# A change to a kernel

A Trainium2 kernel in Tile. Each change is traced through the code before it is run; then its result is given, and at the end why.

## The reference

~~~python
import jax, jax.numpy as jnp
from jax import lax
import numpy as np
D_MODEL = 1024
BATCH = 1
SEQ = 2048
DEPTH = 2
CHUNK = 64
PLE_DIM = 256
N_A = DEPTH // 2
N_B = DEPTH - N_A
POOL_WINDOWS = (2, 4, 8, 16)
N_POOL_GROUPS = len(POOL_WINDOWS)
POOL_GROUP_DIM = D_MODEL // N_POOL_GROUPS
POOL_WMAX = max(POOL_WINDOWS)
SB_HEADS = 16
SB_HEAD_DIM = D_MODEL // SB_HEADS
SB_SCALE = SB_HEAD_DIM ** -0.5
Q_BLOCK = 128
EPS = 1e-6
kernel_name = "yoco_pool_stickbreaking_hybrid"
def rms_norm(x, g):
    xf = x.astype(jnp.float32)
    y = xf * lax.rsqrt(jnp.mean(xf * xf, axis=-1, keepdims=True) + EPS)
    return (y * g.astype(jnp.float32)).astype(x.dtype)
def pool_mixer(h, w_in, w_group, scale, w_out):
    B, S, _ = h.shape
    u, z = jnp.split(h @ w_in, 2, axis=-1)
    u = u.reshape(B, S, N_POOL_GROUPS, POOL_GROUP_DIM)
    uf = u.astype(jnp.float32)
    cs = jnp.cumsum(uf, axis=1)
    cs_ext = jnp.pad(cs, ((0, 0), (POOL_WMAX, 0), (0, 0), (0, 0)))
    pos1 = jnp.arange(1, S + 1)
    means = []
    for g, w in enumerate(POOL_WINDOWS):
        lo = cs_ext[:, POOL_WMAX - w: POOL_WMAX - w + S, g]
        cnt = jnp.minimum(pos1, w).astype(jnp.float32)[None, :, None]
        means.append((cs[:, :, g] - lo) / cnt)
    pooled = (jnp.stack(means, axis=2) - uf).astype(h.dtype)
    mixed = jnp.einsum('bsgc,gcd->bsgd', pooled, w_group).reshape(B, S, D_MODEL) * scale
    return (mixed * jax.nn.silu(z)) @ w_out
def split_heads(t):
    B, S, _ = t.shape
    return t.reshape(B, S, SB_HEADS, SB_HEAD_DIM).transpose(0, 2, 1, 3)
def stick_breaking_attention(q, k, v):
    S = q.shape[2]
    outs = []
    for blk in range(S // Q_BLOCK):
        t0 = blk * Q_BLOCK
        L = t0 + Q_BLOCK
        logits = jnp.einsum('bhtd,bhsd->bhts', q[:, :, t0:L], k[:, :, :L]).astype(jnp.float32) * SB_SCALE
        t_idx = t0 + jnp.arange(Q_BLOCK)[:, None]
        s_idx = jnp.arange(L)[None, :]
        mask = s_idx < t_idx
        log_keep = jnp.where(mask, jax.nn.log_sigmoid(-logits), 0.0)
        later = lax.cumsum(log_keep, axis=log_keep.ndim - 1, reverse=True) - log_keep
        log_a = jax.nn.log_sigmoid(logits) + later
        a = jnp.where(mask, jnp.exp(log_a), 0.0)
        outs.append(jnp.einsum('bhts,bhsd->bhtd', a.astype(v.dtype), v[:, :, :L]))
    return jnp.concatenate(outs, axis=2)
def setup_inputs(seed: int = 0) -> dict:
    key = jax.random.key(seed)
    ks = jax.random.split(key, 20)
    D, C = D_MODEL, POOL_GROUP_DIM
    f32 = jnp.float32
    def nrm(k, shape, fan_in, gain=1.0):
        return jax.random.normal(k, shape, f32) * (gain * fan_in ** -0.5)
    def gain(k, shape):
        return 1.0 + 0.05 * jax.random.normal(k, shape, f32)
    return {
        "x": jax.random.normal(ks[0], (BATCH, SEQ, D), f32),
        "p": jax.random.normal(ks[1], (DEPTH, BATCH, SEQ, PLE_DIM), f32),
        "a_norm": gain(ks[2], (N_A, D)),
        "a_w_in": nrm(ks[3], (N_A, D, 2 * D), D),
        "a_w_group": nrm(ks[4], (N_A, N_POOL_GROUPS, C, C), C),
        "a_scale": gain(ks[5], (N_A, D)),
        "a_w_out": nrm(ks[6], (N_A, D, D), D, 0.5),
        "kv_norm": gain(ks[7], (D,)),
        "w_kv": nrm(ks[8], (D, 2 * D), D),
        "k_norm": gain(ks[9], (SB_HEAD_DIM,)),
        "b_norm": gain(ks[10], (N_B, D)),
        "b_w_in": nrm(ks[11], (N_B, D, 2 * D), D),
        "b_q_norm": gain(ks[12], (N_B, SB_HEAD_DIM)),
        "b_w_out": nrm(ks[13], (N_B, D, D), D, 0.5),
        "ple_w": nrm(ks[14], (DEPTH, PLE_DIM, D), PLE_DIM, 0.5),
        "ple_gate_w": nrm(ks[15], (DEPTH, D, D), D),
    }
def reference(x, p, a_norm, a_w_in, a_w_group, a_scale, a_w_out, kv_norm, w_kv, k_norm,
              b_norm, b_w_in, b_q_norm, b_w_out, ple_w, ple_gate_w):
    B, S, _ = x.shape
    k_sh = v_sh = None
    for i in range(DEPTH):
        if i < N_A:
            h = rms_norm(x, a_norm[i])
            x = x + pool_mixer(h, a_w_in[i], a_w_group[i], a_scale[i], a_w_out[i])
        else:
            j = i - N_A
            if j == 0:
                kv_in = rms_norm(x, kv_norm)
                k_all, v_all = jnp.split(kv_in @ w_kv, 2, axis=-1)
                k_sh = rms_norm(split_heads(k_all), k_norm)
                v_sh = split_heads(v_all)
            h = rms_norm(x, b_norm[j])
            q, z = jnp.split(h @ b_w_in[j], 2, axis=-1)
            q = rms_norm(split_heads(q), b_q_norm[j])
            o = stick_breaking_attention(q, k_sh, v_sh)
            o = o.transpose(0, 2, 1, 3).reshape(B, S, D_MODEL)
            x = x + (o * jax.nn.silu(z)) @ b_w_out[j]
        x = x + (p[i] @ ple_w[i]) * jax.nn.sigmoid(x @ ple_gate_w[i])
    return x
_drawn_inputs = setup_inputs
def setup_inputs(seed=0):
    import zlib
    import numpy as np
    out = dict(_drawn_inputs(seed))
    spreads = {}
    factors = {'a_norm': 3.169,
     'a_scale': 4.426,
     'kv_norm': 6.002,
     'k_norm': 8.0,
     'b_norm': 5.954,
     'b_q_norm': 8.0}
    for name, (base, spread) in spreads.items():
        noise = np.random.default_rng([zlib.crc32(name.encode()), seed]).standard_normal(out[name].shape)
        drawn = base * np.exp(spread * noise) if base else spread * noise
        out[name] = __import__('jax').numpy.asarray(drawn.astype(out[name].dtype))
    for name, factor in factors.items():
        out[name] = (out[name] * factor).astype(out[name].dtype)
    return out
~~~

## The kernel

This version passes the check below.

~~~python
import heapq
from collections import deque
from contextlib import ExitStack
import concourse.bass as bass
import concourse.tile as tile
from concourse import mybir
from concourse._compat import with_exitstack
from concourse.masks import make_identity
F32 = mybir.dt.float32
F32R = mybir.dt.float32r
AF = mybir.ActivationFunctionType
ALU = mybir.AluOpType
AX = mybir.AxisListType
P = 128
D = 1024
S = 2048
KT = D // P
NH = 16
HD = 64
W5 = 512
WB = 256
NSUB = S // W5
EPS = 1e-6
WIN = (2, 4, 8, 16)
HALO = 16
UNITS = 9
LAG_T, LAG_G = 3, 4
def f(ap):
    return ap.bitcast(F32)
@with_exitstack
def trunk_kernel(ctx, tc, x, p, a_norm, wu_t, wz_a, w_group, a_scale, a_w_out, kv_norm, w_kv,
                 k_norm, b_norm, b_w_q, b_w_z, b_q_norm, b_w_out, ple_a, ple_b, gate_a, gate_b, out):
    nc = tc.nc
    V, A, G = nc.vector, nc.scalar, nc.gpsimd
    state = {"solo": True, "boot": True, "hold": False, "turn": 0, "lo": 0}
    class T:
        @staticmethod
        def matmul(*a, **k):
            return held_in_order(nc.tensor.matmul(*a, **k))
        @staticmethod
        def transpose(*a, **k):
            return held_in_order(nc.tensor.transpose(*a, **k))
    def held_in_order(ins):
        return tc.keep_in_program_order(ins) if state["hold"] else ins
    waiting = []
    time = {"now": 0, "seq": 0}
    def after(n, do):
        heapq.heappush(waiting, (time["now"] + n, time["seq"], do))
        time["seq"] += 1
    def store(n, **k):
        after(n, lambda: nc.sync.dma_start(**k))
    def pass_time(n=1):
        time["now"] += n
        while waiting and waiting[0][0] <= time["now"]:
            heapq.heappop(waiting)[2]()
    def timed(gen):
        for _ in gen:
            pass_time()
            yield
    cp = ctx.enter_context(tc.tile_pool(name="cp", bufs=1))
    dram = ctx.enter_context(tc.tile_pool(name="dram", bufs=1, space=bass.MemoryType.DRAM))
    ident = cp.tile([P, P], F32, name="ident")
    make_identity(nc, ident)
    ones = cp.tile([P, 1], F32, name="ones")
    V.memset(ones, 1.0)
    floor = cp.tile([P, W5], F32, name="floor")
    V.memset(floor, 0.0)
    G.affine_select(out=floor[:, W5 - P :], in_=floor[:, W5 - P :], pattern=[[-1, P]], compare_op=ALU.is_gt,
                    fill=1.0, base=0, channel_multiplier=1)
    neghalf = cp.tile([P, 8], F32, name="neghalf")
    V.memset(neghalf, -0.5)
    rcnt = cp.tile([P, 4, HALO], F32, name="rcnt")
    for g, w in enumerate(WIN):
        V.memset(rcnt[:, g, :], 1.0 / w)
        for i in range(w - 1):
            V.memset(rcnt[:, g, i : i + 1], 1.0 / (i + 1))
    g_a = cp.tile([P, KT], F32, name="g_a")
    gains = cp.tile([P, 3 * KT], F32, name="gains")
    g_s, g_b, g_kv = (gains[:, i * KT : (i + 1) * KT] for i in range(3))
    gqk = cp.tile([P, 1], F32, name="gqk")
    gs = cp.tile([P, 2], F32, name="gs")
    halo = [[cp.tile([P, HALO], F32, name=f"halo{o}_{i}") for i in range(2)] for o in range(KT)]
    for o in range(KT):
        V.memset(halo[o][0], 0.0)
    def scratch(name, shape):
        return dram.tile(shape, F32, name=name)
    x2d = [[scratch(f"x2d{s}_{o}", [P, W5]) for o in range(KT)] for s in range(NSUB)]
    zd = [[scratch(f"zd{s}_{o}", [P, W5]) for o in range(KT)] for s in range(NSUB)]
    od = [[scratch(f"od{s}_{o}", [P, 2, W5]) for o in range(KT)] for s in range(NSUB)]
    qd = [[scratch(f"qd{s}_{h}", [2, HD, W5]) for h in range(NH)] for s in range(NSUB)]
    kd = [[scratch(f"kd{s}_{h}", [2, HD, W5]) for h in range(NH)] for s in range(NSUB)]
    vd = [[scratch(f"vd{s}_{b}", [8, P, 4, P]) for b in range(2)] for s in range(NSUB)]
    ve = [[scratch(f"ve{s}_{b}", [4, W5]) for b in range(2)] for s in range(NSUB)]
    pool = ctx.enter_context(tc.tile_pool(name="pool", bufs=2))
    psum = ctx.enter_context(tc.tile_pool(name="psum", bufs=2, space=bass.MemoryType.PSUM))
    def flat(tag, bufs, dt=F32):
        return lambda nm, dt=dt: pool.tile([P, W5], dt, tag=tag, name=nm, bufs=bufs)
    io = flat("io", 4)
    tmp_ = lambda nm: pool.tile([P, HALO + W5], F32, tag="tmp", name=nm, bufs=6)
    tmp = lambda nm: tmp_(nm)[:, 0:W5]
    row = flat("row", 6)
    keyt = flat("kk", 2, F32R)
    valt = flat("vv", 3, F32R)
    qryt = flat("q", 4, F32R)
    ppt = flat("pp", 9)
    pair = lambda nm: pool.tile([P, 2, W5], F32R, tag="act", name=nm, bufs=16)
    t4 = lambda nm: pool.tile([P, 2, W5], F32R, tag="t4", name=nm, bufs=3)
    att = lambda nm: pool.tile([P, 2, W5], F32R, tag="at", name=nm, bufs=3)
    def bank(tag, nm):
        return psum.tile([P, W5], F32, tag=tag, name=nm)
    def dense():
        if not state["solo"]:
            return bank("psd", "psd")
        state["turn"] += 1
        return bank(("psd", "psl", "pso")[state["turn"] % 3], "psd")
    def turned():
        return bank("psa", "pst").rearrange("q (j t) -> q j t", j=4)
    def rsqrt_mean(out_ap, ss, n, tag):
        w = ss.shape[-1]
        ms = pool.tile([P, w], F32, tag=tag + "ms", name="ms")
        G.tensor_scalar(out=ms, in0=ss, scalar1=1.0 / n, scalar2=EPS, op0=ALU.mult, op1=ALU.add)
        G.tensor_tensor(out=out_ap, in0=ms, in1=neghalf[:, 0:w], op=ALU.pow)
    def booted(ins):
        if state["boot"]:
            tc.keep_in_program_order(ins)
    def split(pr, src, lo):
        A.copy(out=pr[:, 0], in_=src)
        lo.tensor_tensor(out=pr[:, 1], in0=src, in1=f(pr[:, 0]), op=ALU.subtract)
    once = {}
    plan = []
    later = []
    wq = {"out": 0, "back": 0, "cap": 1}
    held = deque()
    def put_split(pr, raw, kts, gain):
        if gain is None:
            A.copy(out=pr[:, 0], in_=raw)
            state["lo"] += 1
            (G if state["lo"] % 3 and not state["boot"] else V).tensor_tensor(out=pr[:, 1], in0=raw, in1=f(pr[:, 0]), op=ALU.subtract)
            return
        for i, kt in enumerate(kts):
            g = gain[:, kt : kt + 1]
            booted(A.activation(out=pr[:, 0, i], in_=raw[:, i], func=AF.Identity, scale=g))
            booted(V.scalar_tensor_tensor(out=pr[:, 1, i], in0=raw[:, i], scalar=g, in1=f(pr[:, 0, i]),
                                          op0=ALU.mult, op1=ALU.subtract))
    def unit(key, src, kts, n, gain, keep):
        kk = len(kts)
        pr = pool.tile([P, 2, kk, n], F32R, tag="wpair", name="wpair", bufs=UNITS)
        if key in once:
            nc.sync.dma_start(out=f(pr), in_=once[key])
            return pr, kts
        raw = io("wraw").rearrange("q (k n) -> q k n", k=kk)
        booted(nc.sync.dma_start(out=raw, in_=src[:, kts[0] : kts[-1] + 1]))
        def finish():
            put_split(pr, raw, kts, gain)
            if keep:
                store(70, out=once[key], in_=f(pr))
        if keep:
            once[key] = scratch(f"once{len(once)}", [P, 2, kk, n])
        if state["boot"]:
            later.append(finish)
        else:
            finish()
        return pr, kts
    def pump():
        while wq["out"] < len(plan) and wq["out"] - wq["back"] < wq["cap"]:
            key, src, kts, n, gain, keep = plan[wq["out"]]
            if src is None and (key not in once or wq["out"] < first_chunk):
                return
            held.append(unit(key, src, kts, n, gain, keep))
            wq["out"] += 1
    def take(n):
        pump()
        return [held.popleft() for _ in range(n)]
    def give_back():
        wq["back"] += 1
        pump()
    PAIRS = [(0, 1), (2, 3), (4, 5), (6, 7)]
    def plan_block(nm, src, b, gain=None, keep=False, order=PAIRS):
        for kts in order:
            plan.append(((nm, b, kts), None if src is None else src[b], kts, WB, gain, keep))
    def plan_wide(nm, src, b, gain, keep):
        for kt in range(KT):
            plan.append(((nm, b, kt), src[b], (kt,), W5, gain, keep))
    def plan_kvq(s, b):
        keep = s >= b
        plan_wide("q", b_w_q, b, g_b, keep)
        plan_wide("k", w_kv, b, g_kv, keep)
        plan_wide("v", w_kv, 2 + b, g_kv, keep)
    def plan_group(g):
        plan.append((("wg", g), w_group[g], (0, 1), WB, None, False))
    def plan_post():
        for b in range(4):
            plan_block("bo", b_w_out, b)
        for b in range(4):
            plan_block("bg", gate_b, b)
            plan_block("bl", ple_b, b, order=PAIRS[:1])
    for s in range(NSUB):
        for g in (3, 2, 1, 0):
            if s == 0:
                plan_group(g)
            plan_block("za", wz_a, g, g_a, True)
            plan_block("wf", None, g)
        for b in range(4):
            plan_block("ao", a_w_out, b, keep=True, order=PAIRS[::-1])
        for b in range(4):
            plan_block("ag", gate_a, b, keep=True)
            plan_block("al", ple_a, b, keep=True, order=PAIRS[:1])
        if s:
            plan_kvq(s, 0)
        for b in range(4):
            plan_block("zb", b_w_z, b, g_b, True)
        if not s:
            plan_kvq(s, 0)
        plan_kvq(s, 1)
        if s == 0:
            first_chunk = len(plan)
    for c in range(NSUB):
        plan_post()
    def product(ps, us, acts, c0, back):
        n = len(acts)
        i = 0
        for u, kts in us:
            for e, kt in enumerate(kts):
                hi, lo = (u[:, l, e, c0 : c0 + P] for l in range(2))
                T.matmul(ps, hi, acts[kt][:, 0], start=(i == 0), stop=False)
                yield
                T.matmul(ps, hi, acts[kt][:, 1], start=False, stop=False)
                yield
                i += 1
                T.matmul(ps, lo, acts[kt][:, 0], start=False, stop=(i == n))
                if back and e == len(kts) - 1:
                    give_back()
                yield
    def product2(pss, us, acts):
        n = sum(len(kts) for _, kts in us)
        i = [0, 0]
        for part, back in ((us[:-1], False), (us[-1:], True)):
            for k in range(2):
                for u, kts in part:
                    for e, kt in enumerate(kts):
                        hi, lo = (u[:, l, e, k * P : k * P + P] for l in range(2))
                        T.matmul(pss[k], hi, acts[kt][:, 0], start=(i[k] == 0), stop=False)
                        yield
                        T.matmul(pss[k], hi, acts[kt][:, 1], start=False, stop=False)
                        yield
                        i[k] += 1
                        T.matmul(pss[k], lo, acts[kt][:, 0], start=False, stop=(i[k] == n))
                        yield
        for _ in us:
            give_back()
    maps = {}
    def fold_load(g):
        raws = {}
        for h in range(2):
            for c in range(2):
                raws[c, h] = io("uraw")
                nc.sync.dma_start(out=raws[c, h], in_=wu_t[2 * g + c, :, h * W5 : (h + 1) * W5])
        fold_split(g, raws)
    def fold_split(g, raws):
        parts = maps[g] = {}
        for h in range(2):
            for c in range(2):
                hi, lo = ppt("uh", F32R), ppt("ul", F32R)
                booted(A.copy(out=hi, in_=raws[c, h]))
                booted(V.tensor_tensor(out=lo, in0=raws[c, h], in1=f(hi), op=ALU.subtract))
                parts[c, h] = (hi, lo)
    def fold(g):
        parts = maps.pop(g)
        (wg, _), = take(1)
        for kts in PAIRS:
            ps = dense().rearrange("q (e n) -> q e n", e=2)
            for e, kt in enumerate(kts):
                ks = slice(kt % 4 * P, kt % 4 * P + P)
                for c in range(2):
                    for l, r in ((0, 0), (1, 0), (0, 1)):
                        T.matmul(ps[:, e], parts[c, kt // 4][l][:, ks], wg[:, r, c],
                                 start=(c == 0 and l == r), stop=(c == 1 and r == 1))
                        yield
            pr = pool.tile([P, 2, 2, WB], F32R, tag="wpair", name="wpair", bufs=UNITS)
            for e, kt in enumerate(kts):
                gn = g_a[:, kt : kt + 1]
                booted(A.activation(out=pr[:, 0, e], in_=ps[:, e], func=AF.Identity, scale=gn))
                booted(V.scalar_tensor_tensor(out=pr[:, 1, e], in0=ps[:, e], scalar=gn, in1=f(pr[:, 0, e]),
                                              op0=ALU.mult, op1=ALU.subtract))
            assert plan[wq["out"]][0] == ("wf", g, kts) and wq["out"] - wq["back"] < UNITS
            held.append((pr, kts))
            wq["out"] += 1
            d = once["wf", g, kts] = scratch(f"wf{g}_{kts[0]}", [P, 2, 2, WB])
            store(60, out=d, in_=f(pr))
        give_back()
    def bcast(r, nm):
        ps = turned()
        for j in range(4):
            T.transpose(ps[:, j, :], r[:, j : j + 1].to_broadcast([P, P]), ident)
        rb = pool.tile([P, W5], F32, tag="rb", name="rb" + nm, bufs=2)
        A.copy(out=rb, in_=ps.rearrange("q j t -> q (j t)"))
        return rb
    def token_norm(total, nm):
        ps = turned()
        for j in range(4):
            T.matmul(ps[:, 0, j : j + 1], total[:, j * P : (j + 1) * P], ones, start=True, stop=True)
        return rooted(ps, nm)
    def rooted(ps, nm):
        ss = pool.tile([P, 4], F32, tag="ss" + nm, name="ss")
        A.copy(out=ss, in_=ps[:, 0, 0:4])
        r = pool.tile([P, 4], F32, tag="r" + nm, name="r")
        rsqrt_mean(r, ss, D, nm)
        return r
    def gather_squares(ck, nm, o, src):
        if o == 0:
            ck[nm] = pool.tile([P, W5], F32, tag="acc", name="acc", bufs=1)
            A.activation(out=ck[nm], in_=src, func=AF.Square)
            return
        sq = tmp("sq")
        A.activation(out=sq, in_=src, func=AF.Square)
        G.tensor_tensor(out=ck[nm], in0=ck[nm], in1=sq, op=ALU.add)
    chunk = [{} for _ in range(NSUB)]
    first_x, first_u = [], {}
    def load_first():
        two = [t4("u0") for _ in range(2)]
        for h in range(2):
            for c in range(2):
                first_u[c, h] = f(two[h])[:, c]
                ins = (nc.scalar if c else nc.sync).dma_start(out=first_u[c, h],
                                                             in_=wu_t[6 + c, :, h * W5 : (h + 1) * W5])
                if not c:
                    booted(ins)
            if h == 0:
                pump()
        nc.scalar.dma_start(out=g_a, in_=a_norm)
        for o in range(KT):
            xin = (qryt, ppt, keyt, valt)[(0, 2, 0, 3, 0, 2, 0, 3)[o]]("xin", F32)
            ins = (nc.scalar if o == 1 else nc.sync).dma_start(out=xin, in_=x[o * P : (o + 1) * P, 0:W5])
            if o != 1:
                booted(ins)
            first_x.append(xin)
            if o in (3, 5, 7):
                wq["cap"] += 1
                pump()
        wq["cap"] = UNITS
        pump()
    def cast_first(os):
        for o in os:
            pr = pair("xp")
            booted(A.copy(out=pr[:, 0], in_=first_x[o]))
            booted(V.tensor_tensor(out=pr[:, 1], in0=first_x[o], in1=f(pr[:, 0]), op=ALU.subtract))
            chunk[0].setdefault("x", []).append(pr)
    def square_first(i):
        if i == 0:
            chunk[0]["sums"] = turned()
        sq = tmp("sq")
        booted(A.activation(out=sq, in_=first_x[i], func=AF.Square))
        for j in range(4):
            T.matmul(chunk[0]["sums"][:, 0, j : j + 1], sq[:, j * P : (j + 1) * P], ones,
                     start=(i + j == 0), stop=(i == KT - 1 and j == 3))
    def root_first():
        chunk[0]["r1"] = rooted(chunk[0].pop("sums"), "x")
    def norm_first():
        chunk[0]["rb1"] = bcast(chunk[0].pop("r1"), "x")
    def warm():
        ps = bank("pso", "warm")
        for _ in range(3):
            T.matmul(ps, ident, floor, start=True, stop=True)
    def boot():
        state["hold"] = True
        load_first()
        warm()
        later.pop(0)()
        fold_split(3, first_u)
        run = fold(3)
        def folds(n):
            for _ in range(n):
                next(run, None)
        cast_first(range(4))
        folds(13)
        later.pop(0)()
        cast_first((4, 5))
        later.pop(0)()
        cast_first((6, 7))
        later.pop(0)()
        later.pop(0)()
        folds(36)
        for dst, v in ((g_s, a_scale), (g_b, b_norm), (g_kv, kv_norm), (gs[:, 0:1], k_norm), (gs[:, 1:2], b_q_norm)):
            nc.sync.dma_start(out=dst, in_=v)
        booted(V.scalar_tensor_tensor(out=gqk, in0=gs[:, 1:2], scalar=HD ** -0.5, in1=gs[:, 0:1],
                                      op0=ALU.mult, op1=ALU.mult))
    def prep(s):
        ck = chunk[s]
        ck["x"] = []
        for o in range(KT):
            xin = io("xin")
            nc.sync.dma_start(out=xin, in_=x[o * P : (o + 1) * P, s * W5 : (s + 1) * W5])
            pr = pair("xp")
            split(pr, xin, G)
            ck["x"].append(pr)
            gather_squares(ck, "acc1", o, xin)
            yield
        r = token_norm(ck["acc1"], "x")
        yield
        ck["rb1"] = bcast(r, "x")
        yield
    def silu(ps, rb):
        zr, sg = tmp("zr"), tmp("sg")
        V.tensor_tensor(out=zr, in0=ps, in1=rb, op=ALU.mult)
        A.activation(out=sg, in_=zr, func=AF.Sigmoid)
        G.tensor_tensor(out=zr, in0=zr, in1=sg, op=ALU.mult)
        return zr
    def pooled(s, o, ps, zr):
        ck, g = chunk[s], o // 2
        win = WIN[g]
        ub, us = tmp_("ub"), tmp_("us")
        G.tensor_copy(out=ub[:, 0:HALO], in_=halo[o][s % 2])
        V.tensor_tensor(out=ub[:, HALO:], in0=ps, in1=ck["rb1"], op=ALU.mult)
        G.tensor_copy(out=halo[o][(s + 1) % 2], in_=ub[:, W5 : W5 + HALO])
        cur, lo, sh = ub, 0, 1
        while sh < win:
            lo += sh
            n = HALO + W5 - sh
            V.tensor_tensor(out=us[:, lo:][:, ::-1], in0=cur[:, lo:][:, ::-1], in1=cur[:, lo - sh : n][:, ::-1],
                            op=ALU.add)
            cur, sh = us, sh * 2
        if s == 0:
            t0 = pool.tile([P, HALO], F32, tag="t0", name="t0")
            V.tensor_tensor(out=t0, in0=us[:, HALO : 2 * HALO], in1=rcnt[:, g], op=ALU.mult)
        po = us[:, HALO:]
        V.scalar_tensor_tensor(out=po, in0=po, scalar=1.0 / win, in1=ub[:, HALO:], op0=ALU.mult, op1=ALU.subtract)
        if s == 0:
            V.tensor_tensor(out=po[:, 0:HALO], in0=t0, in1=ub[:, HALO : 2 * HALO], op=ALU.subtract)
        V.scalar_tensor_tensor(out=po, in0=po, scalar=g_s[:, o : o + 1], in1=zr, op0=ALU.mult, op1=ALU.mult)
        pr = pair("mp")
        split(pr, po, G if o > 1 else V)
        ck["m"][o] = pr
    def hooked(gen, hooks):
        for n, _ in enumerate(gen):
            for h in hooks.get(n, ()):
                h()
            yield
    def mixer_first():
        ck = chunk[0]
        ck["m"] = {}
        us = take(4)
        pss = [dense(), dense()]
        yield from product(pss[0], us, ck["x"], 0, 0)
        hooks = {15 + 3 * i: [lambda i=i: square_first(i)] for i in range(3)}
        yield from hooked(product(pss[1], us, ck["x"], P, 1), hooks)
        us = take(4)
        zs = []
        hooks = {3 * i: [lambda i=i: square_first(3 + i)] for i in range(5)}
        hooks[12] += [root_first] + later
        later.clear()
        hooks |= {21: [norm_first], 22: [lambda: zs.extend(silu(ps, ck["rb1"]) for ps in pss)]}
        for k in range(2):
            ps = dense()
            yield from hooked(product(ps, us, ck["x"], k * P, k), {} if k else hooks)
            pooled(0, 6 + k, ps, zs[k])
        state["boot"] = state["hold"] = False
        fold_load(2)
        while later:
            later.pop(0)()
    def mixer(s):
        ck = chunk[s]
        if s == 0:
            yield from mixer_first()
        else:
            ck["m"] = {}
        for g in (3, 2, 1, 0)[s == 0 :]:
            if s == 0:
                yield from fold(g)
            us, zs = take(4), []
            for k in range(2):
                ps = dense()
                yield from product(ps, us, ck["x"], k * P, k)
                zs.append(silu(ps, ck["rb1"]))
            if s == 0 and g:
                fold_load(g - 1)
            us = take(4)
            for k in range(2):
                ps = dense()
                yield from product(ps, us, ck["x"], k * P, k)
                pooled(s, 2 * g + k, ps, zs[k])
    def out_steps(acts, residual):
        res, ahead = [], deque()
        def request(o):
            if o < KT:
                xr = io("xr")
                nc.sync.dma_start(out=xr, in_=residual(o))
                ahead.append(xr)
        request(0)
        request(1)
        for b in range(4):
            us = take(4)
            pss = [dense(), dense()] if b == 0 else []
            if pss:
                yield from product2(pss, us, acts)
            for k in range(2):
                if pss:
                    ps = pss[k]
                else:
                    ps = dense()
                    yield from product(ps, us, acts, k * P, k)
                xr = ahead.popleft()
                request(2 * b + k + 2)
                V.tensor_tensor(out=xr, in0=ps, in1=xr, op=ALU.add)
                pr = pair("x1")
                split(pr, xr, V if k else G)
                res.append(pr)
        return res
    def load_ple(l, c):
        ple = []
        for k in range(2):
            pin = io("pin")
            nc.sync.dma_start(out=pin, in_=p[l, k * P : (k + 1) * P, c * W5 : (c + 1) * W5])
            pr = pair("ple")
            split(pr, pin, V)
            ple.append(pr)
        return ple
    def gate_steps(x1, ple, put, ahead=lambda: None):
        for b in range(4):
            us, ul = take(4), take(1)
            if b == 1:
                ahead()
            pss = [dense(), dense()] if b == 0 else []
            if pss:
                yield from product2(pss, us, x1)
            for k in range(2):
                o = 2 * b + k
                xj = tmp("xj")
                G.tensor_tensor(out=xj, in0=f(x1[o][:, 0]), in1=f(x1[o][:, 1]), op=ALU.add)
                if pss:
                    ps = pss[k]
                else:
                    ps = dense()
                    yield from product(ps, us, x1, k * P, k)
                sg = tmp("sg")
                A.activation(out=sg, in_=ps, func=AF.Sigmoid)
                pl = dense()
                yield from product(pl, ul, ple, k * P, k)
                V.tensor_tensor(out=sg, in0=pl, in1=sg, op=ALU.mult)
                V.tensor_tensor(out=sg, in0=sg, in1=xj, op=ALU.add)
                put(o, sg)
    lag = []
    STEPS = []
    for j in (0, 2):
        STEPS += [(j, kt) for kt in range(4)]
        STEPS += [(j + i, kt + 4 * (1 - i)) for kt in range(4) for i in (1, 0)]
        STEPS += [(j + 1, kt) for kt in range(4, KT)]
    def kvq(s, kind, b):
        ck = chunk[s]
        us = take(KT)
        banks, early = {}, []
        for j, kt in STEPS:
            tk = slice(j * P, (j + 1) * P)
            if kt == 0:
                banks[j] = dense()
            u = us[kt][0]
            for xh, wh in ((0, 0), (1, 0), (0, 1)):
                T.matmul(banks[j], ck["x2"][kt][:, xh, tk], u[:, wh, 0], start=(kt == 0 and xh == wh),
                         stop=(kt == KT - 1 and wh == 1))
                if j == 3 and wh:
                    give_back()
                yield
            if lag and (j, kt) in ((1, 2), (1, 6), (2, 2), (3, 1)):
                lag.pop(0)()
            if kt < KT - 1:
                continue
            done = [(j, banks.pop(j))]
            if "r2" not in ck:
                qs = row("qs")
                A.copy(out=qs, in_=done[0][1])
                early.append((j, qs))
                if j == 0:
                    continue
                ck["r2"] = token_norm(ck["acc2"], "y")
                done = early
            for i, ps in done:
                rj = ck["r2"][:, i : i + 1]
                (valued if kind == "v" else keyed)(s, kind, b, i, ps, rj)
    def valued(s, kind, b, j, ps, rj):
        vr = row("vr")
        A.activation(out=vr, in_=ps, func=AF.Identity, scale=rj)
        vs = tmp("vs")
        before = chunk[s].get("vr") if j else None
        def shift():
            for lo, hi in ((0, 112), (112, P - 1)):
                nc.sync.dma_start(out=vs[lo + 1 : hi + 1], in_=vr[lo:hi])
            if j:
                nc.sync.dma_start(out=vs[0:1], in_=before[P - 1 : P])
            elif s:
                nc.sync.dma_start(out=vs[0:1], in_=ve[s - 1][b][3:4])
            nc.sync.dma_start(out=ve[s][b][j : j + 1], in_=vr[P - 1 : P])
        if not (s or j):
            V.memset(vs[0:1], 0.0)
        chunk[s]["vr"] = vr
        after(12, shift)
        after(40, lambda: differences(s, b, j, vr, vs))
    def differences(s, b, j, vr, vs):
        G.tensor_tensor(out=vs, in0=vs, in1=vr, op=ALU.subtract)
        vs = vs.rearrange("q (h d) -> q h d", d=HD)
        vv = t4("vv").rearrange("q l (h d) -> q (l h d)", d=HD).rearrange("q (h l d) -> q h l d", l=2, d=HD)
        A.copy(out=vv[:, :, 0, :], in_=vs)
        V.tensor_tensor(out=vv[:, :, 1, :], in0=vs, in1=f(vv[:, :, 0, :]), op=ALU.subtract)
        store(16, out=vd[s][b][:, :, j, :].rearrange("h q n -> q h n"),
              in_=f(vv).rearrange("q h e d -> q h (e d)"))
    def keyed(s, kind, b, j, ps, rj):
        qs = row("qs")
        q8 = qs.rearrange("q (h d) -> q h d", d=HD)
        A.activation(out=qs, in_=ps, func=AF.Identity, scale=rj)
        sq = tmp("sqq")
        A.activation(out=sq, in_=qs, func=AF.Square)
        ss = pool.tile([P, 8], F32, tag="ssq", name="ssq")
        V.tensor_reduce(out=ss, in_=sq.rearrange("q (h d) -> q h d", d=HD), op=ALU.add, axis=AX.X)
        rq = pool.tile([P, 8], F32, tag="rq", name="rq")
        rsqrt_mean(rq, ss, HD, "q")
        V.tensor_tensor(out=q8, in0=q8, in1=rq.unsqueeze(2).to_broadcast([P, 8, HD]), op=ALU.mult)
        rows = chunk[s].setdefault((kind, b), [])
        rows.append(qs)
        if j < 3:
            return
        def finish(m):
            pt = turned()
            for i in range(4):
                T.transpose(pt[:, i, :], rows[i][:, m * P : (m + 1) * P], ident)
            pt = pt.rearrange("q j t -> q (j t)")
            hl = t4("hl")
            if kind == "k":
                split(hl, pt, V)
            else:
                A.activation(out=hl[:, 0], in_=pt, func=AF.Identity, scale=gqk)
                V.scalar_tensor_tensor(out=hl[:, 1], in0=pt, scalar=gqk, in1=f(hl[:, 0]),
                                       op0=ALU.mult, op1=ALU.subtract)
            for e in range(2):
                store(18, out=(kd if kind == "k" else qd)[s][8 * b + 2 * m + e].rearrange("l d n -> d l n"),
                      in_=f(hl)[e * HD : (e + 1) * HD])
        for m in range(4):
            lag.append(lambda m=m: finish(m))
    def every(gen, n, side):
        i = 0
        for _ in gen:
            i += 1
            if i % n == 0:
                next(side, None)
            yield
    def put_x2(s):
        ck = chunk[s]
        ck["x2"] = []
        def put(o, t):
            store(12, out=x2d[s][o], in_=t)
            pr = pair("x2")
            split(pr, t, V)
            ck["x2"].append(pr)
            gather_squares(ck, "acc2", o, t)
        return put
    def gate_z(s):
        ck = chunk[s]
        def put(o, zr):
            sg = tmp("sg")
            A.activation(out=sg, in_=zr, func=AF.Sigmoid)
            G.tensor_tensor(out=zr, in0=zr, in1=sg, op=ALU.mult)
            store(20, out=zd[s][o], in_=zr)
        first = []
        if "r2" in ck:
            ck["rb2"] = bcast(ck["r2"], "y")
        else:
            us = take(4)
            pss = [dense(), dense()]
            yield from product2(pss, us, ck["x2"])
            for k in range(2):
                zr = row("zr")
                A.copy(out=zr, in_=pss[k])
                first.append(zr)
            ck["r2"] = token_norm(ck["acc2"], "y")
        for b in range(1 if first else 0, 4):
            us = take(4)
            for k in range(2):
                o = 2 * b + k
                ps = dense()
                for i, _ in enumerate(product(ps, us, ck["x2"], k * P, k)):
                    if first and o == 2 and i == 20:
                        ck["rb2"] = bcast(ck["r2"], "y")
                    if first and o in (2, 3) and i == 21:
                        zr = first[o - 2]
                        V.tensor_tensor(out=zr, in0=zr, in1=ck["rb2"], op=ALU.mult)
                        put(o - 2, zr)
                    yield
                zr = tmp("zr")
                V.tensor_tensor(out=zr, in0=ps, in1=ck["rb2"], op=ALU.mult)
                put(o, zr)
    marks = set()
    def first_part(s):
        ck = chunk[s]
        yield from mixer(s)
        x1 = yield from out_steps(ck["m"], lambda o: x[o * P : (o + 1) * P, s * W5 : (s + 1) * W5])
        ple = load_ple(0, s)
        yield from gate_steps(x1, ple, put_x2(s))
        ck["side"] = prep(s + 1) if s + 1 < NSUB else iter(())
        if not s:
            yield from every(gate_z(s), 48, ck["side"])
        for kind in "qkv":
            yield from every(kvq(s, kind, 0), 48, ck["side"])
        after(60, lambda: marks.add((s, 0)))
        if s:
            yield from every(gate_z(s), 48, ck["side"])
    def second_part(s):
        ck = chunk[s]
        for kind in "qkv":
            if kind == "v" and s + 1 == NSUB:
                load_heads(0, KT)
            yield from every(kvq(s, kind, 1), 96, ck["side"])
        for _ in ck["side"]:
            pass
        after(60, lambda: marks.add((s, 1)))
    heads = {}
    def load_heads(c, n):
        og = heads.setdefault(c, [])
        for h2 in range(len(og), n):
            pr = last.get("pair") if (c, h2) == (NSUB - 1, KT - 1) else None
            if pr is None:
                pr = pair("og")
                nc.sync.dma_start(out=f(pr), in_=od[c][h2])
            og.append(pr)
    def post(c):
        load_heads(c, KT)
        x3 = yield from out_steps(heads[c], lambda o: x2d[c][o])
        ple = load_ple(1, c)
        ahead = (lambda: load_heads(c + 1, 6)) if c + 2 < NSUB else lambda: None
        yield from gate_steps(x3, ple, lambda o, t: store(
            14, out=out[o * P : (o + 1) * P, c * W5 : (c + 1) * W5], in_=t), ahead)
    def stream():
        yield from first_part(0)
        for c in range(NSUB):
            yield from second_part(c)
            if c < NSUB - 1:
                yield from first_part(c + 1)
        for c in range(NSUB - 1):
            yield from post(c)
    kept = []
    def keep(key, src, kts):
        raw = io("kraw").rearrange("q (k n) -> q k n", k=2)
        nc.sync.dma_start(out=raw, in_=src[:, kts[0] : kts[-1] + 1])
        pr = t4("kp").rearrange("q l (k n) -> q l k n", k=2)
        put_split(pr, raw, kts, None)
        d = scratch(f"once{len(once)}", [P, 2, 2, WB])
        store(44, out=d, in_=f(pr))
        once[key] = d
    for b in range(4):
        for kts in PAIRS:
            kept.append((("bo", b, kts), b_w_out[b], kts))
            kept.append((("bg", b, kts), gate_b[b], kts))
        kept.append((("bl", b, PAIRS[0]), ple_b[b], PAIRS[0]))
    def load_q(c, h):
        qa, qb = qryt("qa"), qryt("qb")
        nc.sync.dma_start(out=f(qa), in_=qd[c][h].rearrange("l d n -> (l d) n"))
        left = [0, 1]
        def swap():
            while left:
                l = left.pop()
                A.copy(out=qb[(1 - l) * HD : (2 - l) * HD], in_=qa[l * HD : (l + 1) * HD])
        after(14, swap)
        return qa, qb, swap
    def load_k(kc, h):
        kk = keyt("kk")
        nc.sync.dma_start(out=f(kk), in_=kd[kc][h].rearrange("l d n -> (l d) n"))
        return kk
    def load_v(kc, h):
        vv = valt("vv").rearrange("q (k n) -> q k n", k=4)
        nc.sync.dma_start(out=f(vv), in_=vd[kc][h // 8][h % 8])
        return vv
    def load_ends(c, b):
        en = pool.tile([P, 4, 4], F32, tag="en", name="en")
        for j in range(4):
            nc.sync.dma_start(out=en[:, :, j], in_=ve[c][b][j].rearrange("(m q) -> q m", q=P))
        return en
    last = {}
    ends = {}
    def front(st, j):
        w = (j + 1) * P if st["diag"] else W5
        r0 = W5 - w
        ps = bank("psl", "psl")
        qs = slice(j * P, (j + 1) * P)
        (qa, qb, swap), kk = st["q"], st["k"]
        swap()
        T.matmul(ps[:, :w], qa[:, qs], kk[:, :w], start=True, stop=False)
        T.matmul(ps[:, :w], qb[:, qs], kk[:, :w], start=False, stop=True)
        pp = ppt("pp")
        A.activation(out=pp[:, r0:], in_=ps[:, :w], func=AF.Sigmoid, scale=-1.0)
        def scan():
            least = floor[:, r0:][:, ::-1] if st["diag"] else floor[:, 0:1].to_broadcast([P, w])
            V.tensor_tensor_scan(out=pp[:, r0:][:, ::-1], data0=pp[:, r0:][:, ::-1], data1=least,
                                 initial=1.0 if st["diag"] else st["carry"][j], op0=ALU.mult, op1=ALU.max)
            st["carry"][j] = pp[:, r0 : r0 + 1]
            st["a"].append((pp, r0))
        return scan
    def turn(st, kt):
        j0 = kt if st["diag"] else 0
        pt = bank("psa", "psa")
        for j in range(j0, 4):
            pp, r0 = st["a"][j]
            T.transpose(pt[:, j * P : (j + 1) * P], pp[:, r0 + kt * P : r0 + (kt + 1) * P], ident)
        at = att("at")
        cs = slice(j0 * P, W5)
        A.copy(out=at[:, 0, cs], in_=pt[:, cs])
        st["at"][kt] = at
        return lambda: V.tensor_tensor(out=at[:, 1, cs], in0=pt[:, cs], in1=f(at[:, 0, cs]), op=ALU.subtract)
    def gather(st, kt):
        cs = slice((kt if st["diag"] else 0) * P, W5)
        if st["diag"] and kt == 0:
            st["o"].append(bank("pso", "pso"))
        if st["last"] and kt == 1 and st["h"] % 2:
            st["zt"] = io("zt")
            nc.sync.dma_start(out=st["zt"], in_=zd[st["c"]][st["h"] // 2])
        po, at, vv = st["o"][0], st["at"].pop(kt), st["v"]
        T.matmul(po[:, cs], vv[:, kt, :], at[:, 0, cs], start=(st["diag"] and kt == 0), stop=False)
        T.matmul(po[:, cs], vv[:, kt, :], at[:, 1, cs], start=False, stop=(st["last"] and kt == 3))
        if st["last"] and kt == 3:
            half, os, c, h2 = st["h"] % 2, st["os"], st["c"], st["h"] // 2
            mine, other = slice(half * HD, (half + 1) * HD), slice((1 - half) * HD, (2 - half) * HD)
            A.copy(out=os[mine], in_=po[other])
            V.tensor_tensor(out=os[mine], in0=po[mine], in1=os[mine], op=ALU.add)
            if half:
                gated(c, h2, os, st["zt"])
    def gated(c, h2, os, zt):
        for j in range(4):
            js = slice(j * P, (j + 1) * P)
            A.activation(out=os[:, js], in_=os[:, js], func=AF.Identity, bias=ends[c, h2 // 4][:, h2 % 4, j : j + 1])
        G.tensor_tensor(out=os, in0=os, in1=zt, op=ALU.mult)
        pr = t4("op")
        split(pr, os, G)
        if (c, h2) == (NSUB - 1, KT - 1):
            last["pair"] = pr
        else:
            store(20, out=od[c][h2], in_=f(pr))
    slots = [(c, h, kc) for c in range(NSUB) for h in range(NH) for kc in range(c, -1, -1)]
    active, head = {}, {}
    run = timed(stream())
    def until(mark):
        while mark not in marks:
            next(run)
    def begin(i):
        c, h, kc = slots[i]
        until((c, h // 8))
        if kc == c:
            if h % 8 == 0:
                ends[c, h // 8] = load_ends(c, h // 8)
            os = head["os"] if h % 2 else pool.tile([P, W5], F32, tag="os", name="os", bufs=2)
            head.clear()
            head.update(q=load_q(c, h), carry=[None] * 4, o=[], os=os)
        active[i] = dict(head, c=c, h=h, k=load_k(kc, h), diag=kc == c, last=kc == 0, a=[], at={})
    def begin_v(i):
        c, h, kc = slots[i]
        active[i]["v"] = load_v(kc, h)
    def rate(i):
        c = slots[min(i, len(slots) - 1)][0]
        parts = 66 + (0, 0, -8, -5.5)[c]
        return (parts * 24.0) / (64 * (c + 1) - (5 if c < NSUB - 1 else 0))
    boot()
    until((0, 0))
    state["solo"], state["hold"] = False, True
    begin(0)
    for _ in range(44):
        next(run)
    owed = 0.0
    count = 0
    def fill(share):
        nonlocal owed, count
        owed += share
        while owed >= 1.0:
            next(run, None)
            owed -= 1.0
            count += 1
            if count % 54 == 0 and kept and (1, 1) in marks:
                keep(*kept.pop(0))
    for n in range(2 * len(slots) + LAG_G + 1):
        i, j = divmod(n, 2)
        i2, j2 = divmod(n - LAG_T, 2)
        i3, j3 = divmod(n - LAG_G, 2)
        both = lambda h: (2 * h, 2 * h + 1)
        if 0 <= i3 < len(slots):
            for kt in both(j3):
                gather(active[i3], kt)
            if j3:
                active.pop(i3)
        lows = [turn(active[i2], kt) for kt in both(j2)] if 0 <= i2 < len(slots) else []
        scans = []
        if i < len(slots):
            if j == 0 and i + 1 < len(slots):
                begin(i + 1)
            elif j == 0:
                load_heads(NSUB - 1, 6)
            scans = [front(active[i], jj) for jj in both(j)]
        if j2 == 1 and -1 <= i2 < len(slots) - 1:
            begin_v(i2 + 1)
        for do in lows + scans:
            do()
        fill(2 * rate(i))
    for _ in run:
        pass
    pass_time(100)
    load_heads(NSUB - 1, KT)
    state["solo"], state["hold"] = True, False
    for _ in timed(post(NSUB - 1)):
        pass
    pass_time(100)
    assert not kept and wq["out"] == len(plan)
_OUTS = [((1024, 2048), 'float32')]
def _laid_out(inputs):
    import numpy as np
    def blocks(w, n):
        k, cols = w.shape
        return w.reshape(k // 128, 128, cols // n, n).transpose(2, 1, 0, 3)
    def column(v):
        return v.reshape(-1, 128).T
    a = {k: np.asarray(v) for k, v in inputs.items()}
    a_in, b_in = a["a_w_in"][0], a["b_w_in"][0]
    group = a["a_w_group"][0]
    return {
        "x": a["x"][0].T,
        "p": a["p"][:, 0].transpose(0, 2, 1),
        "a_norm": column(a["a_norm"][0]),
        "wu_t": a_in[:, :1024].T.reshape(8, 128, 1024),
        "wz_a": blocks(a_in[:, 1024:], 256),
        "a_w_group": np.concatenate([blocks(g, 256) for g in group]),
        "a_scale": column(a["a_scale"][0]),
        "a_w_out": blocks(a["a_w_out"][0], 256),
        "kv_norm": column(a["kv_norm"]),
        "w_kv": blocks(a["w_kv"], 512),
        "k_norm": column(np.tile(a["k_norm"], 2)),
        "b_norm": column(a["b_norm"][0]),
        "b_w_q": blocks(b_in[:, :1024], 512),
        "b_w_z": blocks(b_in[:, 1024:], 256),
        "b_q_norm": column(np.tile(a["b_q_norm"][0], 2)),
        "b_w_out": blocks(a["b_w_out"][0], 256),
        "ple_a": blocks(a["ple_w"][0], 256),
        "ple_b": blocks(a["ple_w"][1], 256),
        "gate_a": blocks(a["ple_gate_w"][0], 256),
        "gate_b": blocks(a["ple_gate_w"][1], 256),
    }
def kernel(**inputs):
    import numpy as _np
    import concourse.bacc as _bacc
    import concourse.tile as _tile
    from concourse import mybir as _mybir
    from concourse.bass_utils import run_bass_kernel_spmd as _run
    nc = _bacc.Bacc("TRN2", target_bir_lowering=False, num_devices=1)
    arrays, args = {}, []
    for name, a in _laid_out(inputs).items():
        a = _np.ascontiguousarray(a)
        arrays[f"in_{name}_dram"] = a
        args.append(nc.dram_tensor(f"in_{name}_dram", a.shape, _mybir.dt.from_np(a.dtype), kind="ExternalInput").ap())
    for i, (shape, dtype) in enumerate(_OUTS):
        dt = _mybir.dt.from_np(_np.dtype(dtype))
        args.append(nc.dram_tensor(f"out_{i}_dram", shape, dt, kind="ExternalOutput").ap())
    with _tile.TileContext(nc, schedule_with_timeline_sim=True) as tc:
        trunk_kernel(tc, *args)
    r = _run(nc, [arrays], core_ids=[0])
    got = tuple(r.results[0][f"out_{i}_dram"] for i in range(len(_OUTS)))
    return _np.ascontiguousarray(got[0].T)[None]
~~~

## The check

Each version is built for the chip and then run in the instruction-level simulator with its race detector on. The run must end, and the outputs must be finite and agree with the reference within bounds. A version can fail by a data race, a semaphore race, a deadlock, NaN or inf, wrong values, a read of memory that it has not written, or a refusal by the build. The simulator fills memory that was never written with NaN and refuses most reads of bytes that still belong to an earlier tile. Tile gives a tile its slot at its first write; tiles of one tag take their slots in the order in which the code first writes them, while other ready work may be reordered; a deadlock over slots is found when the kernel is built. The race detector takes semaphore waits and drains, with what follows from them, as order. Queue order serves between TensorE's matmuls and transposes, except in the row-tile case below; on another engine it does not order a compute instruction's write after an earlier compute instruction's read, whatever the distance. It also counts as data races, when nothing orders them, two engines on one PSUM bank and 32-partition quadrant, reads included; two matmuls from different row tiles of one tiling mode into one bank and quadrant; and two Pool instructions in which different Q7 cores both read or both write the same 16 partitions, the cores being counted from each operand's start partition. A wait on an engine's compute instruction covers its earlier compute instructions. Most reads of SBUF or PSUM bytes last written under another tensor's name are refused, padding included.

## Change 1, to the kernel above

~~~diff
--- before.py
+++ after.py
@@ -32,7 +32,7 @@
                  k_norm, b_norm, b_w_q, b_w_z, b_q_norm, b_w_out, ple_a, ple_b, gate_a, gate_b, out):
     nc = tc.nc
     V, A, G = nc.vector, nc.scalar, nc.gpsimd
-    state = {"solo": True, "boot": True, "hold": False, "turn": 0, "lo": 0}
+    state = {"solo": True, "boot": True, "hold": False, "turn": 0, "lo": 0, "since": 0, "until": 0, "next": 0}
     class T:
         @staticmethod
         def matmul(*a, **k):
@@ -559,8 +559,10 @@
                 if j == 3 and wh:
                     give_back()
                 yield
-            if lag and (j, kt) in ((1, 2), (1, 6), (2, 2), (3, 1)):
-                lag.pop(0)()
+            calm = state["solo"] or 8 <= state["since"] <= state["until"] - 4
+            if lag and calm and time["now"] >= max(state["next"], lag[0][0]):
+                lag.pop(0)[1]()
+                state["next"] = time["now"] + 9
             if kt < KT - 1:
                 continue
             done = [(j, banks.pop(j))]
@@ -632,7 +634,7 @@
                 store(18, out=(kd if kind == "k" else qd)[s][8 * b + 2 * m + e].rearrange("l d n -> d l n"),
                       in_=f(hl)[e * HD : (e + 1) * HD])
         for m in range(4):
-            lag.append(lambda m=m: finish(m))
+            lag.append((time["now"] + 28, lambda m=m: finish(m)))
     def every(gen, n, side):
         i = 0
         for _ in gen:
@@ -863,7 +865,9 @@
     def fill(share):
         nonlocal owed, count
         owed += share
+        state["since"], state["until"] = 0, int(owed)
         while owed >= 1.0:
+            state["since"] += 1
             next(run, None)
             owed -= 1.0
             count += 1
~~~

### Trace

1. Hunks in order.
 - `state` gains `since`, `until`, `next`: Python integers only.
 - `kvq`: four fixed pop places become a test on `calm` and on `time["now"]`. A pop runs `finish(m)`, which touches the psa bank, `row` tiles, `t4`, and the stores to `qd`/`kd`.
 - `keyed`: lag entries become pairs, ready 28 ticks after the append.
 - `fill`: resets `since`, sets `until = int(owed)`, counts `since` per tick.

2. Types: the only append now pushes a pair and the only pop calls `[1]()`. `until` as a state key does not clash with the function of that name. Closed.

3. Solo trip, `kvq(0,"k",0)`. Each step is 3 ticks and each `kvq` 32 steps, 96 ticks. Checks fall 3, 6, ... ticks after the append. Pops come at 30, 39, 48, 57. The seventh `row` (j=2) comes at step index 27, tick 84. All four finishes precede it. Closed.

4. Is the window ever empty under `fill`? The share is `2 * rate(i)`:
 - c=0: 2·1584/59 = 53.69
 - c=1: 2·1584/123 = 25.76
 - c=2: 2·1392/187 = 14.89
 - c=3: 2·1452/256 = 11.34

 `8 <= since <= until - 4` gives 8..49 for c=0, about 8..21 for c=1, 8..10 or 8..11 for c=2. For c=3, `until` 11 gives no value, and 12 gives only 8. So the question is which `kvq` runs in c=3.

5. Stream position. `second_part` is 288 ticks. `first_part(s>0)` is 384 + 192 + 240 + 288 + 192 = 1296, so a pair is 1584. At the loop's start the stream is 60 + 44 = 104 ticks into `second_part(0)`. Fills add 32·53.695 = 1718.24, then 64·25.756 = 1648.39, then 96·14.888 = 1429.22: 4795.85 in all. Position at the start of c=3: 104 + 4795 - 3·1584 = 147 ticks into `second_part(3)`. Its q block ended at 96, its k ends at 192, its v at 288. The marks are reached early, so `until` forces no ticks; if it ran, `since` would equal `until` and not be calm.

6. Middle trip, `first_part(3)` in c=2. Its q ends at position 4272 + 96 = 4368, counted from the start of `second_part(0)`. The pops fall in successive fills at about 4401, 4416, 4431, 4446; k runs to 4464 and its seventh row is at 4452. For k's entries, ready at 4492, the pops in v come at about 4506, 4521, 4536, 4551, before v's end at 4560. Late, but drained, and the stores 18 ticks later precede the mark at 4620. Closed.

7. Last trip, `second_part(3)`. q's entries are ready at 124. The fill of ticks 119..132 pops at time 126; that of 133..147 pops at 141. In c=3 the fills are 12, 11, 11, 12, 11, 11, 12, 11, 11, 12, 11, 11, 12, the carried fraction being .846. A check runs on the tick after its third yield. In fill 148..159, `since` 8 is tick 155, time 154, not a multiple of 3. In 182..193 it is time 188, also not. So k ends with two q entries left, and k appends four.

8. v runs from 192 to 288. Fill 216..227: `since` 8 at time 222, a step check, pops q m=2. Fill 250..261: time 256, no check. Fill 284..295: time 290, past v. Five entries remain: q m=3 and all four of k. Even perfect alignment gives at most three pops here, fewer than k's four.

9. Does anything drain them later? Only `kvq` pops `lag`, and v of `second_part(3)` is the last `kvq`. The final assert tests `kept` and `wq`, not `lag`. So `kd[3][8..15]` and `qd[3][14..15]` never get their store.

10. Does a reader follow? Mark (3, 1) depends only on `after(60, ...)`. `begin` for c=3, h=8, kc=3 calls `load_k(3, 8)`, whose `in_=kd[kc][h]` has no writer. `front` multiplies it.

11. Could a slot deadlock come sooner? The seventh row, in k, finds four q rows held by q m=2, traced in v behind v's held matmuls. The rows of k j=0 and j=1 have no `finish` reader traced, so they release after normalisation, and the slot can come from them if slots come from a free pool. A strict rotation would instead lock; that stays a lesser possibility.

12. Forecast: DRAM scratch for the last chunk's second half of keys is read without ever being written, on every schedule. A slot deadlock at build ranks second.

Verdict before the run: it reads memory that it has not written, or goes out of bounds (chance of passing: 4 in 100).

### Result

The version produced NaN or inf.

~~~text
NonfiniteError: kd3_8_349 has 65536 nan elements, 100%
~~~

## Trying a fix

Steps 7 to 9 found this fault: in c=3 the window of `calm` is empty or one tick wide, so k's finishes are never traced. kd3_8 is head 8 of chunk 3; its 65536 NaN elements are all 2·64·512 of `kd[3][8]`, never stored.

~~~diff
--- before.py
+++ after.py
@@ -560,5 +560,5 @@
                     give_back()
                 yield
-            calm = state["solo"] or 8 <= state["since"] <= state["until"] - 4
+            calm = state["solo"] or state["until"] < 13 or 8 <= state["since"] <= state["until"] - 4
             if lag and calm and time["now"] >= max(state["next"], lag[0][0]):
                 lag.pop(0)[1]()
@@ -905,5 +905,5 @@
         pass
     pass_time(100)
-    assert not kept and wq["out"] == len(plan)
+    assert not kept and not lag and wq["out"] == len(plan)
 _OUTS = [((1024, 2048), 'float32')]
 def _laid_out(inputs):
~~~

Fills of 11 or 12 ticks now pop at any check, 9 ticks apart: q's last two near 150 and 159, before k's seventh row at 180; k's four near 222 to 249, before v's seventh row at 276. Longer fills keep their window. Draining only after v would leave eight rows for six slots behind held matmuls. The remaining risk is slot pressure on `t4` or psa at the new places; the stronger assert catches leftover entries. Chance of passing: 86 in 100.

The patched version passed the check.

The run confirms that the last pairs of keys and queries are stored in time; the patched version was not run on a chip. It cures the fault, and none of its lines is a wait. It gives up the calm window in fills of fewer than 13 ticks, which is c=3, but keeps the 28-tick delay and the 9-tick spacing. Smaller margins in `calm` would be another place. The assert was not tested alone.

## Why change 1 failed

Work put in a list is in the program only if some later call pops it, and a mark set by `after(60, ...)` orders nothing that was not traced. The rule comes from the code and the check's NaN fill. A chip would be harmed: the store is absent from the program, so `front` would multiply whatever bytes that scratch holds.

The passing kernel popped at four fixed places in every `kvq`, so four entries always drained in the next one.

The trace in hindsight. The forecast was right. Steps 7 to 9 decided it: the pops at 126, 141 and 222 recount, as do the five entries left and the absence of any later drain. Step 10 named the reader whose tensor was reported.

One step is false. Step 4, "8..49 for c=0": the carried fraction of 53.69 makes `int(owed)` 53 or 54, so the upper end is 49 or 50; nothing rests on it.

Step 11 left open how slots are granted. The result settles it for this version: the build finished, so no slot deadlock was found, and the patched version passed too. The missing `qd[3][14..15]` stores follow from the code, but the message does not show them.

To carry over. When fixed call places for deferred work become a timing window, compute the window for every rate the loop uses and check that every entry a reader needs is popped, and its delayed store issued, before that reader is traced, above all at the last drain site.
